# A change to a kernel

A Trainium2 kernel in raw Bass. Each change is traced through the code before it is run; then its result is given, and at the end why.

## The inputs

From the reference program:

~~~python
D_MODEL = 2048
BATCH = 1
SEQ = 512
DEPTH = 1
MLA_V_DIM = 128
MLA_HEADS = (D_MODEL // 2) // MLA_V_DIM
MLA_NOPE_DIM = 128
MLA_ROPE_DIM = 64
MLA_QK_DIM = MLA_NOPE_DIM + MLA_ROPE_DIM
Q_LORA_RANK = 512
KV_LORA_RANK = 512
ROPE_THETA = 10000.0
SWA_HEAD_DIM = 64
SWA_HEADS = (D_MODEL // 2) // SWA_HEAD_DIM
SWA_KV_HEADS = 2
SWA_GROUP = SWA_HEADS // SWA_KV_HEADS
WINDOW = 128
NUM_BUCKETS = 32
MAX_DISTANCE = 128
Q_BLOCK = 128
MIX_WIDTH = MLA_HEADS * MLA_V_DIM + SWA_HEADS * SWA_HEAD_DIM
D_FF = ((-(-8 * D_MODEL // 3)) + 255) // 256 * 256
IN_SIZES = (Q_LORA_RANK, KV_LORA_RANK, MLA_ROPE_DIM,
            SWA_HEADS * SWA_HEAD_DIM, SWA_KV_HEADS * SWA_HEAD_DIM, SWA_KV_HEADS * SWA_HEAD_DIM)
IN_WIDTH = sum(IN_SIZES)
RMS_EPS = 1e-6
NEG_INF = -1e30
kernel_name = "hymba_mla_swa_sink_t5_sandwich"
_drawn_inputs = setup_inputs
def setup_inputs(seed: int = 0) -> dict:
    key = jax.random.key(seed)
    ks = jax.random.split(key, 20)
    f32 = jnp.float32
    def w(k, shape, fan_in):
        return jax.random.normal(k, shape, f32) * fan_in ** -0.5
    def gain(k, shape):
        return 1.0 + 0.05 * jax.random.normal(k, shape, f32)
    x = jax.random.normal(ks[0], (BATCH, SEQ, D_MODEL), f32)
    positions = jnp.broadcast_to(jnp.arange(SEQ, dtype=jnp.int32)[None, :], (BATCH, SEQ))
    return {
        "x": x,
        "positions": positions,
        "g_mix_pre": gain(ks[1], (DEPTH, D_MODEL)),
        "w_in": w(ks[2], (DEPTH, D_MODEL, IN_WIDTH), D_MODEL),
        "g_cq": gain(ks[3], (DEPTH, Q_LORA_RANK)),
        "g_ckv": gain(ks[4], (DEPTH, KV_LORA_RANK)),
        "w_uq": w(ks[5], (DEPTH, Q_LORA_RANK, MLA_HEADS * MLA_QK_DIM), Q_LORA_RANK),
        "w_ukv": w(ks[6], (DEPTH, KV_LORA_RANK, MLA_HEADS * (MLA_NOPE_DIM + MLA_V_DIM)), KV_LORA_RANK),
        "sinks": 0.5 * jax.random.normal(ks[7], (DEPTH, SWA_HEADS), f32),
        "rel_bias": 0.5 * jax.random.normal(ks[8], (NUM_BUCKETS, SWA_HEADS), f32),
        "w_o": w(ks[9], (DEPTH, MIX_WIDTH, D_MODEL), MIX_WIDTH),
        "g_mix_post": gain(ks[10], (DEPTH, D_MODEL)),
        "g_ffn_pre": gain(ks[11], (DEPTH, D_MODEL)),
        "w_gate": w(ks[12], (DEPTH, D_MODEL, D_FF), D_MODEL),
        "w_up": w(ks[13], (DEPTH, D_MODEL, D_FF), D_MODEL),
        "w_down": w(ks[14], (DEPTH, D_FF, D_MODEL), D_FF),
        "g_ffn_post": gain(ks[15], (DEPTH, D_MODEL)),
    }
def setup_inputs(seed=0):
    import zlib
    import numpy as np
    out = dict(_drawn_inputs(seed))
    spreads = {}
    factors = {'sinks': 8.0}
    for name, (base, spread) in spreads.items():
        noise = np.random.default_rng([zlib.crc32(name.encode()), seed]).standard_normal(out[name].shape)
        drawn = base * np.exp(spread * noise) if base else spread * noise
        out[name] = __import__('jax').numpy.asarray(drawn.astype(out[name].dtype))
    for name, factor in factors.items():
        out[name] = (out[name] * factor).astype(out[name].dtype)
    return out
~~~

## The kernel

This version passes the check below. Parts that the changes do not touch are left out, as marked.

~~~python
import math
from contextlib import ExitStack
import numpy as np
import concourse.bass as bass
from concourse import mybir
F32 = mybir.dt.float32
F32R = mybir.dt.float32r
I32 = mybir.dt.int32
ALU = mybir.AluOpType
ACT = mybir.ActivationFunctionType
AX = mybir.AxisListType
P = 128
D = 2048
S = 512
DFF = 5632
TB = S // P
KD = D // P
# ... lines 18 to 20 left out
NOPE = 128
# ... lines 22 to 28 left out
EPS = 1e-6
NEG = -1e30
MLA_SCALE = 1.0 / math.sqrt(NOPE + ROPE)
# ... lines 32 to 40 left out
Q_SQ = [what for what, _, _ in IN_PANELS].index("sq")
Q_UNITS = Q_SQ + 2
# ... lines 43 to 71 left out
    half = NUM_BUCKETS // 2
# ... lines 73 to 81 left out
    half = ROPE // 2
    f = np.float32(ROPE_THETA) ** (-np.arange(half, dtype=np.float32) / np.float32(half))
    return np.tile(f.astype(np.float32), P // half)[:, None]
def build(nc, x, positions, g_mix_pre, w_in, g_cq, g_ckv, w_uq, w_ukv, sinks, rel_bias, w_o,
          g_mix_post, g_ffn_pre, w_gate, w_up, w_down, g_ffn_post, buckets, inv_freq, out):
    ctx = ExitStack()
    with ctx:
# ... lines 89 to 116 left out
        ssum, mean, root, y0, yy, cc_, rstd = (cols(TB) for _ in range(7))
        st = sb("st", 222, [P, 4, 6, 4])
        ss4 = sb("ss4", 222.375, [P, TB, 4])
        act_hi0 = sb("act_hi0", 54, [P, KD, S], F32R)
        act_lo0 = sb("act_lo0", 86, [P, KD, S], F32R)
        xin = sb("xin", 118, [P, TB, D])
        junk0 = sb("junk0", 150, [P, D])
# ... lines 124 to 130 left out
        rcol0 = sb("rcol0", 176, [P, TB, P])
# ... lines 132 to 145 left out
        sv_parts = sb("sv_parts", 194, [P, TB, 2, P], F32R)
# ... lines 147 to 154 left out
        vn = [sb("vn_hi", 86, [P, TB, 256], F32R), sb("vn_lo", 90, [P, TB, 256], F32R)]
# ... lines 156 to 166 left out
        mp = [sb(f"mp{b}", 170 + 8 * b, [P, TB, S]) for b in range(2)]
# ... lines 168 to 170 left out
        mixn = sb("mixn", 102, [P, 2, D])
        x1 = [sb(f"x1_{half}", kb, [P, 2, D]) for half, kb in enumerate((54, 86))]
        gpost = sb("gpost", 182, [P, D])
# ... lines 174 to 205 left out
        g_row = sb("g_row", 158, [P, D])
        junk6 = sb("junk6", 52, [P, 512])
        x1_row = [sb(f"x1_row{t}", kb, [P, D]) for t, kb in enumerate((126, 118, 134, 174))]
# ... lines 209 to 214 left out
        x1_dram = nc.dram_tensor("x1_dram", (TB, P, D), F32, kind="Internal").ap()
# ... lines 216 to 223 left out
        y_out = sem("y_out")
# ... lines 225 to 228 left out
        row_out = sem("row_out")
        rows_out = sem("rows_out")
        pos_in = sem("pos_in")
# ... lines 232 to 239 left out
        root_done = sem("root_done")
# ... lines 241 to 288 left out
        x1_in = [sem(f"x1_in{t}") for t in range(TB)]
# ... lines 290 to 292 left out
        link_s = sem("link_s")
        brow_ready = sem("brow_ready")
        gain_cols = sem("gain_cols")
        mean_done = sem("mean_done")
# ... lines 297 to 314 left out
        rstd_ready = sem("rstd_ready")
# ... lines 316 to 319 left out
        y_ready = sem("y_ready")
# ... lines 321 to 340 left out
        out_v = out[0].rearrange("(t p) n -> t p n", p=P)
# ... lines 342 to 358 left out
        def split_parts(q, slot):
# ... lines 360 to 369 left out
            for c0, w, a in ((0, NOPE, 0), (NOPE, ROPE, 2 * NOPE)):
                hi, lo = (k4(t, 384)[:, :, a:a + 2 * w].rearrange("p k (h n) -> p k h n", h=2)
                          for t in (whi[slot], low_part(q)))
                out_.append((hi, src[:, :, :, c0:c0 + w], lo))
# ... lines 374 to 384 left out
        PT_ZERO = slice(896, 1024)
# ... lines 386 to 396 left out
        def piece_cols(i):
            return slice(P * PIECES[i][0], P * PIECES[i][1])
        def split_hi(q, slot):
            if q >= Q_OUT:
                nc.scalar.wait_ge(o_in[(q - Q_OUT) % 3], 16 * ((q - Q_OUT) // 3 + 1))
            else:
                nc.scalar.wait_ge(raw_in[slot], q * 8 if slot == 0 else (q - 1) * 8 + 16)
                if q == Q_MLA:
                    nc.scalar.wait_ge(uq_in, 48)
            if not isinstance(q, int) or q >= 2:
                nc.scalar.wait_ge(used, q - 1)
            for dst, src, _ in split_parts(q, slot):
                last = nc.scalar.activation(dst, src, ACT.Copy)
            last.then_inc(hi_ready, 1)
        def split_lo(q, slot):
            nc.vector.wait_ge(hi_ready, q + 1)
            for hi, src, dst in split_parts(q, slot):
                last = nc.vector.tensor_tensor(dst, src, f(hi), ALU.subtract)
            last.then_inc(lo_ready, 1)
        def stat(u, kind):
            return st[:, u % 4, kind, :]
        MAXI, NEGM, SINKN, SINKE, TOTAL, RECI = range(6)
# ... lines 419 to 436 left out
        def panel_windows(q):
            if q < Q_UNITS:
                return ()
            return (UNITS + q - Q_KR + 3,) if q >= Q_KR - 1 else (2 * (q - Q_UNITS), 2 * (q - Q_UNITS) + 1)
# ... lines 441 to 491 left out
        def y_part(t, half):
            return ((y[5], y[4]), (y[6], y[3]))[t // 2][half][:, t % 2, :]
# ... lines 494 to 501 left out
        EXTRA = FIRST_PAIR[-2] // 2
        def forms_before(b):
            return 7 * b + max(0, b - EXTRA)
        def h_form(b, i):
            return forms_before(b) + i + (b >= EXTRA)
        STORE_AT = {(3, 2): 0, (4, 0): 1, (4, 3): 2, (5, 1): 3, (6, 0): 4, (6, 2): 5, (6, 3): 6}
        def hf(c, f_, j, h, t):
            if f_ < 6:
                part = hfs[f_][0][:, j, h, :]
            elif c == 0:
                part = hfs6_first[:, j, h, :]
            else:
                part = hfs[6][j // 2][:, j % 2, h, :]
            return part[:, P * t:P * t + P]
        def ring(r, n):
            if n < 14:
# ... lines 518 to 523 stand in the diff
            return (0, 5, 1, 2, 3, 4, 6) if b == 0 else (0, 1, 2, 3, 4, 5, 6)
        def unit_no(b, f_, v):
            return 28 * b + 4 * order(b).index(f_) + v_order(b, f_).index(v)
        def v_order(b, f_):
            return (2, 3, 0, 1) if (b, f_) == (0, 0) else (0, 1, 2, 3)
        def unit_place(u):
            if u < 2:
                return early_hi[u], early_lo[u]
            return unit_hi[u % 3], unit_lo[u % 3]
        def sums_before(b):
            return 8 * b - 4 if b else 0
        def t1_count(b, half):
            return (2, 1)[half] if b == 0 else sums_before(b) + half + 1
        def product_bank(b, f_):
            return pair_[(7 * b + order(b).index(f_)) % 4]
        def c_order(b):
# ... lines 540 to 570 left out
        def shared(t):
            return slice(0, 1024 if t < TB - 1 else 512)
# ... lines 573 to 578 left out
        def _(sp_):
# ... lines 580 to 585 left out
            def load_x(n):
                cols_n = slice(P * X_CHUNKS[n][0], P * X_CHUNKS[n][1])
                sp_.dma_start(xin[:, :, cols_n], x_cols[:, :, cols_n]).then_inc(x_in[n], 16)
            def load_piece(q, i):
                ks, c = slice(*PIECES[i]), IN_PANELS[q][2]
# ... lines 591 to 615 left out
            for p in range(PAIRS):
                q = Q_MLA + 2 * p
                if p == 0:
                    first = k4(raw[q % 2], 384)
                    for c0, w, a in ((192, 128, 128), (NOPE, ROPE, 256), (192 + NOPE, ROPE, 320), (0, 128, 0)):
                        if a == 128:
                            fetch(q, wuq_v[:, :, c0:c0 + w], first[:, :, a:a + w])
                        else:
                            sp_.dma_start(first[:, :, a:a + w], wuq_v[:, :, c0:c0 + w]).then_inc(uq_in, 16)
# ... lines 625 to 631 left out
            def load(b, what, half):
# ... lines 633 to 635 left out
                for w_v, c0 in ((wg_v, 0), (wu_v, 256)):
                    sp_.dma_start(w_place(b, what, half)[:, :, c0:c0 + 256],
                                  w_v[:, two, 4 * half:4 * half + 4, n0:n0 + 256]).then_inc(slot_in[slot][half], 16)
            for i in range(O_PANELS):
# ... lines 640 to 657 left out
                if i == 27:
                    sp_.wait_ge(x1_out, 32)
                    sp_.wait_ge(sumsq_x, 2 * TB)
# ... lines 661 to 702 left out
            sp_.wait_ge(x1_ready, TB)
# ... lines 704 to 746 left out
            for n in range(PLAIN + 3):
# ... lines 748 to 764 left out
                done = n - 3
                if done == 13:
                    sp_.wait_ge(d_done, 14)
                    fetch_w(1, 0, 1, 0, w_b21, b21_in)
                if done >= 0 and done // 7 % 2 and done // 14 + 1 < len(CHUNKS):
                    sp_.wait_ge(d_done, done + 1)
                    fetch_h(done // 14 + 1, done % 7)
                if done == PLAIN - 6:
                    sp_.wait_ge(d_done, done + 1)
                    forms_stored(FF_PAIRS)
                    sp_.dma_start(f(hf_a21[:, :, :, :]).rearrange("p j h n -> p j (h n)"),
                                  h_a21).then_inc(a21_in, 16)
                if done == PLAIN - 5:
                    sp_.wait_ge(d_done, done + 1)
                    sp_.dma_start(g_row[:, :], g_ffn_post.broadcast_to([P, D])).then_inc(g_row_in, 16)
            for n in range(PLAIN, FORMS):
# ... lines 781 to 792 stand in the diff
            def make(ins):
                n[0] += 1
                ins.then_inc(made, 1)
            make(nc.gpsimd.memset(ident[:, :], 0.0))
            make(nc.gpsimd.memset(turn, 1.0))
            make(nc.gpsimd.memset(ones[:, :], 1.0))
            pool.wait_ge(made, 3)
            make(nc.gpsimd.memset(relaug[NUM_BUCKETS:NUM_BUCKETS + 1, :], 1.0))
            pool.wait_ge(made, 4)
            make(nc.gpsimd.affine_select(out=ident[:, :], in_=ident[:, :], compare_op=ALU.not_equal, fill=1.0,
                                         base=0, pattern=[[-1, P]], channel_multiplier=1))
            for b in range(2):
                pool.wait_ge(made, 5 + b)
                make(nc.gpsimd.memset(turn[64 * b:64 * b + 32, :], -1.0))
            pool.wait_ge(made, 7)
            def add_squares(n, j):
# ... lines 809 to 811 left out
                nc.gpsimd.tensor_tensor(sq_sum[n][:, :], sq_sum[n][:, :], sqt[:, :], ALU.add).then_inc(sq_added, 1)
# ... lines 813 to 820 left out
            for u in range(UNITS):
# ... lines 822 to 826 left out
                nc.gpsimd.tensor_tensor(blk, blk, stat(u, RECI).unsqueeze(2).broadcast_to([P, 4, 256 - lo]),
                                        ALU.mult).then_inc(s_norm, 1)
# ... lines 829 to 847 left out
            def add_t2_to_b11(half):
# ... lines 849 to 851 left out
                nc.gpsimd.dma_start(w_slot[s1][half][:, :, :], w_slot[s2][half][:, :, :],
                                    accum_op=ALU.add).then_inc(t3_in[half], 16)
            def add_b21_to_t2(half):
# ... lines 855 to 858 left out
                nc.gpsimd.dma_start(w_slot[s2][half][:, :, :], w_slot[s1][half][:, :, :],
                                    accum_op=ALU.add).then_inc(t4_in[half], 16)
            pool.wait_ge(x_sum, S3_0)
            nc.gpsimd.dma_start(x_raw(1, 0), x_raw(6, 0), accum_op=ALU.add).then_inc(s1_in, 16)
# ... lines 863 to 865 left out
                add_b21_to_t2(half)
        @block.scalar
        def _(act):
            def copy_hi(dst, src, scale=None):
                if scale is None:
                    nc.scalar.activation(dst, src, ACT.Copy).then_inc(act_h, 1)
                else:
                    nc.scalar.activation(dst, src, ACT.Copy, scale=scale).then_inc(act_h, 1)
            def token_squares(src, junk, t0, t1):
                for t in range(t0, t1):
                    if sumsqs[0]:
                        act.wait_ge(sumsq_x, sumsqs[0])
                    nc.scalar.activation(junk[:, :], src[:, t, :], ACT.Square,
                                         accum_out=ssum[:, t:t + 1]).then_inc(sumsq_x, 1)
                    sumsqs[0] += 1
            sumsqs = [0]
# ... lines 882 to 887 stand in the diff
            for c in range(KD):
                if c in PIECE_AT:
                    q, i = PIECE_AT[c]
                    act.wait_ge(piece_in[q][i], 16)
                    nc.scalar.activation(whi[q][:, piece_cols(i)], raw[q][:, piece_cols(i)],
                                         ACT.Copy).then_inc((first_hi, first_hi, hi_ready)[i], 1)
                if c == 0:
                    act.wait_ge(gain_cols, 1)
                act.wait_ge(tr, c + 1)
                copy_hi(act_hi0[:, c, :], chunk_bank(c), gpre[:, c:c + 1])
            for n in range(4):
                act.wait_ge(x_in[n], 16)
            token_squares(xin, junk0, 0, 2)
            split_hi(2, 0)
            token_squares(xin, junk0, 2, TB)
            act.wait_ge(mean_done, 1)
            nc.scalar.activation(root[:, :], mean[:, :], ACT.Sqrt).then_inc(root_done, 1)
# ... lines 905 to 910 stand in the diff
            def split_queries_hi(j):
                act.wait_ge(taken, Q_SQ + j + 1)
                if j >= 4:
                    act.wait_ge(s_qk, 4 * (j // 2 - 1))
                for e in range(2):
                    rows = slice(64 * e, 64 * e + 64)
                    last = nc.scalar.activation(sq_parts[j // 2 % 2][rows, 2 * (j % 2) + e, :], sq[j % 2][rows, :],
                                                ACT.Copy)
                last.then_inc(q_hi, 1)
            def load_band(gh):
                act.dma_start(bias_t[gh % 2][:, :, :],
                              bass.AP(tensor=bias_all.tensor, offset=4 * gh * BIAS_W + 127,
                                      ap=[[16 * BIAS_W - 1, P], [BIAS_W, 4], [1, 256]])
                              ).then_inc(band_in[gh % 2], 16)
            def transposed_out(u):
# ... lines 926 to 930 left out
            def window(s):
# ... lines 932 to 939 left out
                if s < UNITS:
                    gh, _, n, lo = unit(s)
                    act.wait_ge(s_max, s + 1)
                    for hd in range(4):
                        nc.scalar.activation(sp[s % 4][:, hd, lo:256], sp[s % 4][:, hd, lo:256], ACT.Exp,
                                             bias=stat(s, NEGM)[:, hd:hd + 1], scale=SWA_SCALE,
# ... lines 946 to 960 left out
            def latent_root(n):
                act.wait_ge(mean_done, n + 2)
                nc.scalar.activation(root[:, :], mean[:, :], ACT.Sqrt).then_inc(root_done, 1)
            def latent_hi(n):
                for i in range(KL):
                    act.wait_ge(normed, KL * n + i + 1)
                    copy_hi(latent[n][0][:, i, :], craw[n][:, i, :])
            for q in range(Q_KR):
                what, j, _ = IN_PANELS[q]
                if q == Q_SQ:
                    act.wait_ge(rows_out, 16)
                    load_band(0)
                if q == Q_SQ + 1:
                    load_band(1)
                for s in panel_windows(q):
                    window(s)
                if what == "sq":
# ... lines 978 to 984 stand in the diff
                if q == 2:
                    act.wait_ge(angle_done, 1)
                    act.wait_ge(made, 7)
                    nc.scalar.activation(sin_t[:, :], ang[:, :], ACT.Sin, scale=turn).then_inc(sines, 1)
                    nc.scalar.activation(kk[:, :], ang[:, :], ACT.Sin, scale=0.5).then_inc(sines, 1)
                if q == LATENT_AT[0]:
                    latent_root(0)
                    latent_hi(0)
                if what == "sk":
                    act.wait_ge(taken, q + 1)
                    copy_hi(sk_parts[0][:, :, :], skd[:, :, :])
                if q == Q_SQ:
                    act.wait_ge(sv_t, 1)
                    copy_hi(sv_parts[:, :, :, 0:64], bank[4].rearrange("p (b g d) -> p b g d", b=TB, g=2))
            latent_root(1)
# ... lines 1000 to 1003 left out
            for half in range(2):
                a = slice(1024 * half, 1024 * half + 1024)
# ... lines 1006 to 1010 left out
            def exponentials(h):
                act.wait_ge(m_neg, h + 1)
                for i in range(TB):
                    blk = mp[h % 2][:, i, 0:P * (i + 1)]
                    nc.scalar.activation(blk, blk, ACT.Exp, bias=stat(h, NEGM)[:, i:i + 1],
                                         scale=MLA_SCALE, accum_out=stat(h, TOTAL)[:, i:i + 1]
# ... lines 1017 to 1039 left out
            for p in range(PAIRS):
                q, proj = Q_MLA + 2 * p, PROJ * p
                if p:
                    split_hi(q + 2, q % 2)
# ... lines 1044 to 1051 left out
                if p == 0:
                    copy_from(r_done, 2, kr[0][:, :], kraw[:, :])
                    split_hi(q + 2, q % 2)
# ... lines 1055 to 1061 left out
                split_hi(q + 3, (q + 1) % 2)
# ... lines 1063 to 1066 left out
                else:
                    mix_hi(3)
                    split_hi(Q_OUT + 2, Q_OUT % 2)
# ... lines 1070 to 1072 left out
                    split_hi(Q_OUT + 3, (Q_OUT + 1) % 2)
# ... lines 1074 to 1076 left out
            act.dma_start(gpost[:, :], g_mix_post.broadcast_to([P, D])).then_inc(gpost_in, 16)
# ... lines 1078 to 1087 left out
            def x_squares(t):
                act.wait_ge(x1_ready, t + 1)
                act.wait_ge(o_sq, 8 if t < 2 else 16)
                for h in range(2):
                    act.wait_ge(sumsq_x, TB + 2 * t + h)
                    nc.scalar.activation(junk5[:, :], x1[t // 2][:, t % 2, 1024 * h:1024 * h + 1024], ACT.Square,
                                         accum_out=ss4[:, t, h:h + 1]).then_inc(sumsq_x, 1)
            def x_copies(half, j):
                for kk in range(4 * j, 4 * j + 4):
# ... lines 1097 to 1100 left out
                    for e in range(2):
                        place = ((a11_raw(j), x_raw(4, j)), (x_raw(1, j), x_raw(6, j)))[half][e]
                        nc.scalar.activation(place[:, kk % 4, :], bank[4 + kk % 4][:, 256 * e:256 * e + 256], ACT.Copy,
                                             scale=gffn[:, 2 * kk + e:2 * kk + e + 1]).then_inc(x_scaled, 1)
# ... lines 1105 to 1119 left out
            for i in range(O_PANELS):
                half, g, j, cb, kg = o_panel(i)
                if 2 <= i < O_PANELS - 2:
                    split_hi(Q_OUT + i + 2, (Q_OUT + i) % 2)
# ... lines 1124 to 1126 left out
                if i == 16:
                    root_of(0, 2, 4)
# ... lines 1129 to 1154 left out
            def copy_p1(b):
# ... lines 1156 to 1158 left out
                else:
                    act.wait_ge(x1_out, 16 * TB)
                nc.scalar.activation(c_p1[:, :, :], product_bank(b, 0)[:, :, :], ACT.Copy).then_inc(p1_copied, 1)
            def silu(b, i):
# ... lines 1163 to 1165 left out
                nc.scalar.activation(c[:, 0, 0:256], c[:, 0, 0:256], ACT.Silu, scale=rstd[:, 2 * rows:2 * rows + 1])
                nc.scalar.activation(c[:, 1, 0:256], c[:, 1, 0:256], ACT.Silu,
                                     scale=rstd[:, 2 * rows + 1:2 * rows + 2]).then_inc(c_silu, 1)
            def take_ht(b, i):
# ... lines 1170 to 1172 left out
                else:
                    act.wait_ge(x1_out, 16 * TB)
# ... lines 1175 to 1195 left out
            root_of(2, 3, 5)
            first_units(0, 1, 2)
            root_of(3, 4, 6)
# ... lines 1199 to 1225 left out
            root_of(0, TB, 7)
# ... lines 1227 to 1296 left out
            def y_square(t, half, cb):
                if squared(t, half, cb) > 1:
                    act.wait_ge(y_sq, squared(t, half, cb) - 1)
                nc.scalar.activation(junk6[:, :], y_part(t, half)[:, 512 * cb:512 * cb + 512], ACT.Square,
# ... lines 1301 to 1318 left out
                    form_of_h_hi(ROUNDS - 1, n - 5)
            for n in range(PLAIN, FORMS):
                plain_hi(n)
            act.wait_ge(y_mixed, mixed(0, 0))
            y_square(0, 0, 0)
            y_square(1, 0, 0)
            act.wait_ge(y_mixed, mixed(0, 3))
            y_square(0, 1, 0)
            y_square(1, 1, 0)
            act.wait_ge(*evictions(PLAIN))
            y_square(0, 0, 1)
            y_square(1, 0, 1)
            act.wait_ge(y_mixed, mixed(0, 6))
            for half in range(2):
                y_square(2, half, 0)
                y_square(3, half, 0)
# ... lines 1335 to 1351 stand in the diff
            def link(ins):
                chain[0] += 1
                ins.then_inc(link_s, 1)
                dve.wait_ge(link_s, chain[0])
            def sub_lo(dst, src, hi):
                lows[0] += 1
                dve.wait_ge(act_h, lows[0])
                nc.vector.tensor_tensor(dst, src, f(hi), ALU.subtract).then_inc(act_l, 1)
            def scaled_lo(dst, src, g, hi):
                lows[0] += 1
                dve.wait_ge(act_h, lows[0])
                nc.vector.scalar_tensor_tensor(out=dst, in0=src, scalar=g, in1=f(hi), op0=ALU.mult,
                                               op1=ALU.subtract).then_inc(act_l, 1)
            lows = [0]
            def inverse_root(v, r, y, a, c, res):
                link(nc.vector.reciprocal(y, r))
                link(nc.vector.tensor_tensor(a, v, y, ALU.mult))
                link(nc.vector.tensor_tensor(a, a, y, ALU.mult))
                link(nc.vector.tensor_scalar(c, a, -0.5, 1.5, ALU.mult, ALU.add))
                return nc.vector.tensor_tensor(res, y, c, ALU.mult)
            dve.wait_ge(gains_mm, 1)
            nc.vector.tensor_copy(gpre, bank[7][:, 0:KD]).then_inc(gain_cols, 1)
            def norm_column(col, count):
                dve.wait_ge(sumsq_x, TB * count)
                nc.vector.tensor_scalar(mean, ssum, 1.0 / D, EPS, ALU.mult, ALU.add).then_inc(mean_done, 1)
                dve.wait_ge(root_done, (1, 7)[count - 1])
                link(inverse_root(mean, root, y0, yy, cc_, rstd))
                for t in range(TB):
                    last = nc.vector.tensor_scalar(col[:, t, :], ones[:, :], rstd[:, t:t + 1], None, ALU.mult)
# ... lines 1381 to 1383 left out
                nc.vector.tensor_copy(row[:, :], bank[4]).then_inc(rrow_ready, 1)
                dve.wait_ge(rrow_ready, count)
            for c in range(KD):
                if c in PIECE_AT:
                    q, i = PIECE_AT[c]
                    a = piece_cols(i)
                    dve.wait_ge((first_hi, first_hi, hi_ready)[i], piece_count(q, i))
                    nc.vector.tensor_tensor(wlo[q][:, a], raw[q][:, a], f(whi[q][:, a]),
                                            ALU.subtract).then_inc((first_lo, first_lo, lo_ready)[i], 1)
                scaled_lo(act_lo0[:, c, :], chunk_bank(c), gpre[:, c:c + 1], act_hi0[:, c, :])
            dve.wait_ge(cols_in, 32)
            link(nc.vector.tensor_scalar(sink_neg, sink, -1.0, None, ALU.mult))
            dve.wait_ge(gains_mm, 2)
            nc.vector.tensor_copy(gains[:, KD:], bank[5][:, KD:N_GAIN]).then_inc(gain_cols, 1)
            dve.wait_ge(bias_mm, 1)
            nc.vector.tensor_scalar(brow[:, :], bank[6][0:16, 0:BIAS_W], 1.0 / SWA_SCALE, None,
# ... lines 1400 to 1408 stand in the diff
                link(nc.vector.tensor_scalar(kk[:, :], kk[:, :], MAGIC, None, ALU.subtract))
                link(nc.vector.tensor_scalar(kh[:, :], kk[:, :], 1.0 / 2048, MAGIC, ALU.mult, ALU.add))
                link(nc.vector.tensor_scalar(kh[:, :], kh[:, :], MAGIC, None, ALU.subtract))
                link(nc.vector.scalar_tensor_tensor(out=kk[:, :], in0=kh[:, :], scalar=-2048.0, in1=kk[:, :],
                                                    op0=ALU.mult, op1=ALU.add))
            def angles():
                for c in two_pi_pieces():
                    link(nc.vector.scalar_tensor_tensor(out=ang[:, :], in0=kh[:, :], scalar=-2048.0 * c,
                                                        in1=ang[:, :], op0=ALU.mult, op1=ALU.add))
                    link(nc.vector.scalar_tensor_tensor(out=ang[:, :], in0=kk[:, :], scalar=-c, in1=ang[:, :],
                                                        op0=ALU.mult, op1=ALU.add))
                nc.vector.tensor_scalar(ang[:, :], ang[:, :], 3.1415925, -3.1415925, ALU.min,
                                        ALU.max).then_inc(angle_done, 1)
            def latent_mean(n):
                dve.wait_ge(sumsq_c, n + 1)
                nc.vector.tensor_scalar(mean, latent_bank(n)[:, 0:TB], 1.0 / LORA, EPS, ALU.mult,
                                        ALU.add).then_inc(mean_done, 1)
            def latent_columns(n):
                dve.wait_ge(mean_done, n + 2)
                dve.wait_ge(root_done, n + 2)
                link(inverse_root(mean, root, y0, yy, cc_, rstd))
                for t in range(TB):
                    last = nc.vector.tensor_scalar(rcol0[:, t, :], ones[:, :], rstd[:, t:t + 1], None, ALU.mult)
                last.then_inc(lcol_ready, 1)
            def latent_norm(n):
                dve.wait_ge(lrow_mm, n + 1)
                for i in range(KL):
                    nc.vector.scalar_tensor_tensor(out=craw[n][:, i, :], in0=craw[n][:, i, :],
                                                   scalar=(gcq, gckv)[n][:, i:i + 1], in1=latent_row(n),
                                                   op0=ALU.mult, op1=ALU.mult).then_inc(normed, 1)
# ... lines 1439 to 1441 left out
            def split_queries_lo(j):
                dve.wait_ge(q_hi, j + 1)
                for e in range(2):
                    rows, other = slice(64 * e, 64 * e + 64), slice(64 - 64 * e, 128 - 64 * e)
# ... lines 1446 to 1449 left out
            def value_add(u):
                gh, _, n, _ = unit(u)
                dve.wait_ge(s_low, u + 1)
                for e in range(2):
                    high, low = (t[0:64, 256 * e:256 * e + 256].rearrange("p (c n) -> p c n", c=2)
                                 for t in (bank[7], pv_low))
                    c0 = 2 * (gh % 2)
                    last = nc.vector.tensor_tensor(mix_s[gh // 2][64 * e:64 * e + 64, c0:c0 + 2, P * n:P * n + P],
                                                   high, low, ALU.add)
                last.then_inc(s_out, 1)
            def reciprocal_of(u):
                dve.wait_ge(s_exp, u + 1)
                link(nc.vector.tensor_tensor(stat(u, MAXI), stat(u, TOTAL), stat(u, SINKE), ALU.add))
                nc.vector.reciprocal(stat(u, RECI), stat(u, MAXI)).then_inc(s_reci, 1)
            def window(s):
                if s < UNITS:
# ... lines 1466 to 1471 left out
                    for hd in range(4):
                        scores = score_bank(hd).rearrange("p (e k) -> p e k", e=2)[:, hd % 2, lo:256]
                        last = nc.vector.tensor_tensor_reduce(
                            sp[s % 4][:, hd, lo:256], scores, bias_t[gh % 2][:, hd, lo:256], 1.0, -3e38,
                            ALU.add, ALU.max, stat(s, MAXI)[:, hd:hd + 1])
                    link(last)
                    heads = slice(4 * gh, 4 * gh + 4)
                    nc.vector.scalar_tensor_tensor(out=stat(s, NEGM), in0=stat(s, MAXI), scalar=-SWA_SCALE,
                                                   in1=sink_neg[:, heads], op0=ALU.mult,
                                                   op1=ALU.min).then_inc(s_max, 1)
                    dve.wait_ge(s_max, s + 1)
                    nc.vector.tensor_tensor(stat(s, SINKN), stat(s, NEGM), sink[:, heads],
                                            ALU.add).then_inc(s_sink, 1)
# ... lines 1485 to 1494 left out
            def rotate(src, n, a, b, dst):
                link(nc.vector.tensor_tensor(a[:, :], src, cos_t[:, :], ALU.mult))
                dve.wait_ge(r_swap, 64 * (n + 1))
                link(nc.vector.tensor_tensor(b[:, :], b[:, :], sin_t[:, :], ALU.mult))
                nc.vector.tensor_tensor(dst[:, :], a[:, :], b[:, :], ALU.add).then_inc(r_done, 1)
            def first_values_lo(half):
                dve.wait_ge(*((ukv_hi, 1), (hi_ready, Q_UKV + 1))[half])
                slot, a = Q_UKV % 2, slice(1024 * half, 1024 * half + 1024)
# ... lines 1503 to 1509 left out
            for q in range(N_IN):
                what, j, _ = IN_PANELS[q]
                b = in_bank(q)
                if q == Q_KR:
                    latent_mean(1)
                    split_lo(Q_MLA, Q_MLA % 2)
                    latent_columns(1)
                    latent_norm(1)
                for i, s in enumerate(panel_windows(q)):
                    window(s)
                    if i == 0 and q < Q_KR:
                        split_lo(q + 1, (q + 1) % 2)
# ... lines 1522 to 1528 left out
                def take(dst, rows=slice(0, P)):
                    return nc.vector.tensor_tensor(dst, b[rows, :], rrow0[rows, :], ALU.mult)
                dve.wait_ge(used, q + 1)
                if what in ("ckv", "cq"):
                    take(craw[("cq", "ckv").index(what)][:, j, :]).then_inc(taken, 1)
                elif what == "kr":
                    link(take(kr_low[0:64, :], slice(64, 128)))
                    link(take(kraw[0:64, :], slice(0, 64)))
                    nc.vector.tensor_tensor(kraw[64:128, :], kraw[0:64, :], kr_low[0:64, :], ALU.add)
                    nc.vector.tensor_tensor(kraw[0:64, :], kraw[0:64, :], kr_low[0:64, :],
                                            ALU.add).then_inc(taken, 1)
                elif what == "sk":
                    for i in range(4):
                        g, e = i // 2, i % 2
                        last = take(skd[64 * e:64 * e + 64, g, :], slice(64 * g, 64 * g + 64))
                    last.then_inc(taken, 1)
                elif what == "sv":
                    take(svt[:, :]).then_inc(taken, 1)
                else:
                    if j == 0:
# ... lines 1549 to 1555 stand in the diff
                if q == 2:
                    angles()
                if q == 3:
                    dve.wait_ge(sines, 2)
                    link(nc.vector.tensor_tensor(kk[:, :], kk[:, :], kk[:, :], ALU.mult))
                    link(nc.vector.tensor_scalar(cos_t[:, :], kk[:, :], -2.0, 1.0, ALU.mult, ALU.add))
                if q == LATENT_AT[0]:
                    latent_mean(0)
                    latent_columns(0)
                    latent_norm(0)
                    latent_lo(0)
                if what == "sk":
                    sub_lo(sk_parts[1][:, :, :], skd[:, :, :], sk_parts[0][:, :, :])
                if q == Q_SQ:
                    sub_lo(sv_parts[:, :, :, 64:128], bank[4].rearrange("p (b g d) -> p b g d", b=TB, g=2),
                           sv_parts[:, :, :, 0:64])
            def maxima(h):
# ... lines 1573 to 1576 left out
                for i in range(TB):
                    w = P * (i + 1)
                    dve.wait_ge(m_qk, 4 * h + i + 1)
                    nc.vector.tensor_tensor_reduce(
                        mp[h % 2][:, i, 0:w], bank[i][:, 0:w], tri[:, 384 - P * i:512], 1.0, -3e38,
                        ALU.add, ALU.max, stat(h, MAXI)[:, i:i + 1]).then_inc(m_max, 1)
                dve.wait_ge(m_max, 4 * h + 4)
                nc.vector.tensor_scalar(stat(h, NEGM), stat(h, MAXI), -MLA_SCALE, None,
                                        ALU.mult).then_inc(m_neg, 1)
            def probabilities(h):
                dve.wait_ge(m_exp, 4 * h + 4)
                link(nc.vector.reciprocal(stat(h, RECI), stat(h, TOTAL)))
                for i in range(TB):
                    blk = mp[h % 2][:, i, 0:P * (i + 1)]
                    nc.vector.tensor_scalar(blk, blk, stat(h, RECI)[:, i:i + 1], None,
                                            ALU.mult).then_inc(m_norm, 1)
# ... lines 1593 to 1601 left out
            for p in range(PAIRS):
                q = Q_MLA + 2 * p
                if p:
                    split_lo(q + 2, q % 2)
# ... lines 1606 to 1617 left out
                for hh in range(2):
                    rows, other = slice(64 * hh, 64 * hh + 64), slice(64 - 64 * hh, 128 - 64 * hh)
                    sub_lo(qr[hh][other, :], t_a[rows, :], qr[hh][rows, :])
                if p == 0:
                    sub_lo(kr[1][:, :], kraw[:, :], kr[0][:, :])
                    split_lo(q + 2, q % 2)
# ... lines 1624 to 1633 left out
                split_lo(q + 3, (q + 1) % 2)
# ... lines 1635 to 1638 left out
                else:
                    mix_lo(3)
                    split_lo(Q_OUT + 2, Q_OUT % 2)
                    mix_lo(0)
                    split_lo(Q_OUT + 3, (Q_OUT + 1) % 2)
            def group_rstd(t0, t1, n_squares, n_root, n_rstd, meanwhile):
                c = slice(t0, t1)
                dve.wait_ge(o_sq, n_squares)
                link(nc.vector.tensor_reduce(ssum[:, c], ss4[:, c, :], AX.X, ALU.add))
                nc.vector.tensor_scalar(mean[:, c], ssum[:, c], 1.0 / D, EPS, ALU.mult,
                                        ALU.add).then_inc(mean_done, 1)
                meanwhile()
                dve.wait_ge(root_done, n_root)
                inverse_root(mean[:, c], root[:, c], y0[:, c], yy[:, c], cc_[:, c],
                             rstd[:, c]).then_inc(rstd_ready, 1)
                dve.wait_ge(rstd_ready, n_rstd)
            def mix_take(half, cb, t):
                dve.wait_ge(o_sq, mix_squared(half, cb, t))
                nc.vector.tensor_tensor(mixn[:, t, 512 * cb:512 * cb + 512], o_block(half, cb, t),
                                        gpost[:, 512 * cb:512 * cb + 512], ALU.mult).then_inc(o_taken, 1)
            def residual(t):
# ... lines 1660 to 1662 left out
                nc.vector.scalar_tensor_tensor(out=x1[half][:, t % 2, :], in0=mixn[:, t % 2, :],
                                               scalar=rstd[:, t:t + 1], in1=x1[half][:, t % 2, :], op0=ALU.mult,
                                               op1=ALU.add).then_inc(x1_ready, 1)
            def x_sum_of(which):
# ... lines 1667 to 1672 left out
                elif which == S1_1:
                    dve.wait_ge(x_sum, S3_1)
                    last = nc.vector.tensor_tensor(a21, a21, a22, ALU.add)
# ... lines 1676 to 1682 left out
            def x_form_lo(f_, j=0):
# ... lines 1684 to 1687 left out
                else:
                    a = slice(4 * j, 4 * j + 4)
# ... lines 1690 to 1699 left out
            def weight_sum(b, form, half):
                s1, s2, s3 = (w_slot[slot][half][:, :, :] for slot in slots(b))
                t1 = w_early[:, :, :] if (b, half) == (0, 1) else s2
                if form == 1:
                    dve.wait_ge(*loaded(b, "b11", half))
                    dve.wait_ge(*loaded(b, "b12", half))
                    nc.vector.tensor_tensor(t1, t1, s1, ALU.subtract).then_inc(g_sum, 1)
                elif form == 2:
# ... lines 1708 to 1712 left out
                    a, c = (s3, t1) if b else (t1, s3)
# ... lines 1714 to 1724 left out
            for i in range(2, O_PANELS - 2):
                half, g, j, cb, kg = o_panel(i)
                split_lo(Q_OUT + i + 2, (Q_OUT + i) % 2)
# ... lines 1728 to 1742 left out
            def c_sum(b, k):
# ... lines 1744 to 1753 left out
                nc.vector.tensor_tensor(dst, a, product_bank(b, f_)[:, :, :],
                                        ALU.subtract if turned else ALU.add).then_inc(c_added, 1)
            def gate(b, i):
                c, rows, _ = h_block(i)
                dve.wait_ge(c_silu, 4 * b + i + 1)
                for t in range(2):
                    last = nc.vector.scalar_tensor_tensor(
                        out=c[:, t, 0:256], in0=c[:, t, 256:512], scalar=rstd[:, 2 * rows + t:2 * rows + t + 1],
                        in1=c[:, t, 0:256], op0=ALU.mult, op1=ALU.mult)
                last.then_inc(c_gated, 1)
            def form_of_h_sum(b, k):
# ... lines 1765 to 1775 left out
                dst, a, c, op = ((s3, a11, a21, ALU.subtract), (a21, a21, a22, ALU.add), (s2, a22, s3, ALU.subtract),
# ... lines 1777 to 1828 left out
            dve.wait_ge(sumsq_x, 3 * TB)
            link(nc.vector.tensor_reduce(ssum, ss4[:, :, 0:2], AX.X, ALU.add))
            nc.vector.tensor_scalar(mean, ssum, 1.0 / D, EPS, ALU.mult, ALU.add).then_inc(mean_done, 1)
# ... lines 1832 to 1839 left out
            dve.wait_ge(root_done, 7)
            inverse_root(mean, root, y0, yy, cc_, rstd).then_inc(x_rstd, 1)
# ... lines 1842 to 1931 left out
            def product_add(n):
# ... lines 1933 to 1935 left out
                nc.vector.tensor_tensor(a, a, pair_[product_pair(n)][:, :, :], ALU.add).then_inc(d_added, 1)
            def combine(cb, k):
# ... lines 1938 to 1944 left out
                nc.vector.tensor_tensor(y_of(a, cb), y_of(a, cb), y_of(b, cb), ALU.add).then_inc(y_mixed, 1)
            def block_add(q):
# ... lines 1947 to 1949 left out
                nc.vector.tensor_tensor(a, a, pair_[product_pair(PLAIN + q)][:, :, :], ALU.add).then_inc(d_added, 1)
            def row_add(t, half):
                dve.wait_ge(d_done, PLAIN + 2 + 2 * (t - 2) + half + 1)
                a = y_part(t, half)[:, 512:1024]
                nc.vector.tensor_tensor(a, a, pair_[product_pair(PLAIN + 2 + half)][:, t - 2, :],
                                        ALU.add).then_inc(d_added, 1)
            def y_times_gain(t, half, cb):
                dve.wait_ge(y_sq, squared(t, half, cb))
                a = y_part(t, half)[:, cb * 512:cb * 512 + 512]
                g = g_row[:, half * 1024 + cb * 512:half * 1024 + cb * 512 + 512]
                nc.vector.tensor_tensor(a, a, g, ALU.mult).then_inc(gained, 1)
# ... lines 1961 to 1992 left out
                combine(0, k)
            dve.wait_ge(g_row_in, 16)
            block_add(0)
            for half in range(2):
                y_times_gain(0, half, 0)
                y_times_gain(1, half, 0)
            for k in range(4, 7):
                combine(0, k)
            y_times_gain(0, 0, 1)
            y_times_gain(1, 0, 1)
            block_add(1)
            for half in range(2):
                y_times_gain(2, half, 0)
                y_times_gain(3, half, 0)
            def y_rstd(t0, t1, n_squares, n_root, n_rstd, n_gained, meanwhile):
# ... lines 2008 to 2027 stand in the diff
                        y_times_gain(t, half, 1)
            y_rstd(0, 2, squared(1, 1, 1), 8, 4, 12, lambda: late_gains(0, 2, (1,)))
            row_add(2, 0)
            y_residual(0)
            y_residual(1)
            row_add(2, 1)
            y_rstd(2, 3, squared(2, 1, 1), 9, 5, 14, lambda: late_gains(2, 3, (0, 1)))
            row_add(3, 0)
            y_residual(2)
            late_gains(3, 4, (0,))
            row_add(3, 1)
            y_rstd(3, 4, squared(3, 1, 1), 10, 6, 16, lambda: late_gains(3, 4, (1,)))
            y_residual(3)
        @block.tensor
        def _(pe):
# ... lines 2043 to 2052 left out
            def x_transpose(c):
# ... lines 2054 to 2057 left out
                for t in range(TB):
# ... lines 2059 to 2071 left out
            def norm_row(col, count):
                pe.wait_ge(rcol_ready, count)
                for t in range(TB):
# ... lines 2075 to 2103 left out
            def latent_sum(n):
# ... lines 2105 to 2108 left out
                for t in range(TB):
# ... lines 2110 to 2113 left out
            def latent_rows(n):
                pe.wait_ge(lcol_ready, n + 1)
                for t in range(TB):
                    last = nc.tensor.transpose(latent_row(n)[:, P * t:P * t + P], rcol0[:, t, :], ident[:, :])
                last.then_inc(lrow_mm, 1)
            def window(s):
                if s < UNITS:
# ... lines 2121 to 2123 left out
                    if s == 0:
                        pe.wait_ge(mean_done, 2)
# ... lines 2126 to 2128 left out
                    keys = slice(P * n - P + lo, P * n + P)
# ... lines 2130 to 2161 left out
            for q in range(2, N_IN):
# ... lines 2163 to 2187 left out
                if q == Q_SQ:
                    pe.wait_ge(taken, Q_SQ)
                    for t in range(TB):
# ... lines 2191 to 2202 left out
            def queries(p, hh):
# ... lines 2204 to 2206 left out
                elif hh == 0:
                    pe.wait_ge(mean_done, 3)
# ... lines 2209 to 2211 left out
                for k in range(KL):
                    c0 = NOPE * hh
                    last = three(bank[1 + hh], (hi[:, k, c0:c0 + P], lo[:, k, c0:c0 + P]),
                                 (cq[0][:, k, :], cq[1][:, k, :]), k == 0, k == KL - 1)
                last.then_inc((m_proj, used)[hh], 1)
            def keys_of(p, hh):
                hi, lo = k4(whi[Q_UKV % 2]), k4(low_part(Q_UKV + 2 * p))
                for k in range(KL):
                    c0 = 256 * hh
                    last = three(bank[hh], (hi[:, k, c0:c0 + P], lo[:, k, c0:c0 + P]),
# ... lines 2222 to 2231 left out
            def scores(h):
                p, hh = h // 2, h % 2
                done = N_KR + PER_PAIR * p if p else N_CKV
                for i in (range(TB) if hh else (0, 1, 3, 2)):
# ... lines 2236 to 2247 left out
                for i in range(TB):
# ... lines 2249 to 2266 left out
            def values(h):
# ... lines 2268 to 2275 left out
                for j, n in enumerate((1, 2, 3, 3)):
# ... lines 2277 to 2281 left out
                    last = three(value_bank(h)[:, 512 - w:512], [vn[m][:, j, P * hh:P * hh + P] for m in range(2)],
                                 pt, j == 0, j == TB - 1)
# ... lines 2284 to 2474 left out
def kernel(**inputs):
# ... lines 2476 to 2484 left out
    out = nc.dram_tensor("out_dram", (1, S, D), F32, kind="ExternalOutput").ap()
# ... lines 2486 to 2488 left out
~~~

## The check

Each version is built for the chip and then run in the instruction-level simulator with its race detector on. The run must end, and the outputs must be finite and agree with the reference within bounds. A version can fail by a data race, a semaphore race, a deadlock, NaN or inf, wrong values, a read of memory that it has not written, or a refusal by the build. The simulator fills memory that was never written with NaN and refuses most reads of bytes that still belong to an earlier tile. The race detector takes semaphore waits and drains, with what follows from them, as order. Queue order serves between TensorE's matmuls and transposes, except in the row-tile case below; on another engine it does not order a compute instruction's write after an earlier compute instruction's read, whatever the distance. It also counts as data races, when nothing orders them, two engines on one PSUM bank and 32-partition quadrant, reads included; two matmuls from different row tiles of one tiling mode into one bank and quadrant; and two Pool instructions in which different Q7 cores both read or both write the same 16 partitions, the cores being counted from each operand's start partition. A wait on an engine's compute instruction covers its earlier compute instructions. Most reads of SBUF or PSUM bytes last written under another tensor's name are refused, padding included.

## Change 1, to the kernel above

~~~diff
--- before.py
+++ after.py
@@ -518,6 +518,8 @@
                 half = 2 * (n % 2)
                 return r[n % 4 // 2][:, half:half + 2, :]
             return r[(n + 3) % 4][:, 0:CHUNKS[n // 14], :]
+        def y_pieces(t):
+            return ((0, 512), (512, 1024)) if t == TB - 1 else ((0, 1024),)
         def xf(f_, h, kk, t):
             return (xf_hi, xf_lo)[h][f_][:, kk, P * t:P * t + P]
         def order(b):
@@ -781,12 +783,16 @@
                 t = (1, 3, 0, 2)[n - PLAIN]
                 sp_.wait_ge(d_lo, n + 1)
                 sp_.dma_start(x1_row[t][:, :], x1_dram[t]).then_inc(x1_in[t], 16)
-            for t in range(TB):
+            for t in range(TB - 1):
                 for half in range(2):
                     sp_.wait_ge(y_ready, 2 * t + half + 1)
                     a = slice(1024 * half, 1024 * half + 1024)
                     sp_.dma_start(out_v[t][:, a], x1_row[t][:, a]).then_inc(y_out, 16)
-            sp_.wait_ge(y_out, 16 * 2 * TB)
+            for piece in (1, 3):
+                sp_.wait_ge(y_ready, 2 * (TB - 1) + piece + 1)
+                a = slice(512 * piece, 512 * piece + 512)
+                sp_.dma_start(out_v[TB - 1][:, a], x1_row[TB - 1][:, a]).then_inc(y_out, 16)
+            sp_.wait_ge(y_out, 16 * (2 * (TB - 1) + 4))
         @block.gpsimd
         def _(pool):
             n = [0]
@@ -882,6 +888,9 @@
             def root_of(t0, t1, n):
                 act.wait_ge(mean_done, n)
                 nc.scalar.activation(root[:, t0:t1], mean[:, t0:t1], ACT.Sqrt).then_inc(root_done, 1)
+            def y_root_of(t0, t1, n):
+                act.wait_ge(mean_done, n)
+                nc.scalar.activation(root[:, t0:t1], mean[:, t0:t1], ACT.Sqrt, scale=-1.0).then_inc(root_done, 1)
             act.dma_start(gpre_rows[:, :], g_mix_pre[0].rearrange("(c p) -> c p", p=P)).then_inc(gpre_in, 16)
             act.wait_ge(made, 3)
             nc.scalar.activation(ss4[:, 0, 0:1], ones[:, 0:1], ACT.Copy)
@@ -905,6 +914,7 @@
             act.wait_ge(brow_ready, 1)
             act.dma_start(pos_i[:, :], positions.broadcast_to([P, S])).then_inc(pos_in, 16)
             act.dma_start(bias_row, brow[:, :]).then_inc(row_out, 16)
+            split_hi(3, 1)
             act.wait_ge(row_out, 16)
             act.dma_start(bias_all, bias_row.rearrange("h w -> (h w)").unsqueeze(0)
                           .broadcast_to([P, 16 * BIAS_W])).then_inc(rows_out, 16)
@@ -978,7 +988,7 @@
                     split_queries_hi(j)
                 if what == "ckv":
                     latent_square(q)
-                if q > 0:
+                if q > 1:
                     split_hi(q + 2, q % 2)
                 if what == "cq":
                     latent_square(q)
@@ -1335,17 +1345,21 @@
             act.wait_ge(*evictions(PLAIN + 1))
             y_square(0, 1, 1)
             y_square(1, 1, 1)
-            root_of(0, 2, 8)
+            y_root_of(0, 2, 8)
             act.wait_ge(*evictions(PLAIN + 2))
             y_square(2, 0, 1)
             act.wait_ge(*evictions(PLAIN + 3))
             y_square(2, 1, 1)
-            root_of(2, 3, 9)
+            y_root_of(2, 3, 9)
             act.wait_ge(*evictions(PLAIN + 4))
             y_square(3, 0, 1)
             act.wait_ge(*evictions(PLAIN + 5))
             y_square(3, 1, 1)
-            root_of(3, 4, 10)
+            y_root_of(3, 4, 10)
+            for piece in (0, 2):
+                act.wait_ge(y_ready, 2 * (TB - 1) + piece + 1)
+                a = slice(512 * piece, 512 * piece + 512)
+                act.dma_start(out_v[TB - 1][:, a], x1_row[TB - 1][:, a]).then_inc(y_out, 16)
         @block.vector
         def _(dve):
             chain = [0]
@@ -1400,9 +1414,11 @@
                                     ALU.mult).then_inc(brow_ready, 1)
             split_lo(2, 0)
             norm_column(rcol0, 1)
+            split_lo(3, 1)
             take_norm_row(rrow0, 1)
             def turns():
                 dve.wait_ge(pos_in, 16)
+                dve.wait_ge(row_out, 16)
                 link(nc.vector.tensor_copy(ang[:, :], pos_i[:, :]))
                 link(nc.vector.tensor_scalar(ang[:, :], ang[:, :], invf, None, ALU.mult))
                 link(nc.vector.tensor_scalar(kk[:, :], ang[:, :], 1.0 / TWO_PI, MAGIC, ALU.mult, ALU.add))
@@ -1549,7 +1565,7 @@
                         dve.wait_ge(act_l, N_CQ + 1)
                     take(sq[j % 2][:, :]).then_inc(taken, 1)
                     split_queries_lo(j)
-                if 0 < q < Q_UNITS - 1:
+                if 1 < q < Q_UNITS - 1:
                     split_lo(q + 2, q % 2)
                 if q == 1:
                     turns()
@@ -2008,20 +2024,27 @@
                 c = slice(t0, t1)
                 dve.wait_ge(y_sq, n_squares)
                 link(nc.vector.tensor_reduce(ssum[:, c], ss4[:, c, :], AX.X, ALU.add))
-                nc.vector.tensor_scalar(mean[:, c], ssum[:, c], 1.0 / D, EPS, ALU.mult,
+                nc.vector.tensor_scalar(mean[:, c], ssum[:, c], -4.0 / D, -4.0 * EPS, ALU.mult,
                                         ALU.add).then_inc(mean_done, 1)
                 meanwhile()
                 dve.wait_ge(root_done, n_root)
-                inverse_root(mean[:, c], root[:, c], y0[:, c], yy[:, c], cc_[:, c],
-                             rstd[:, c]).then_inc(rstd_ready, 1)
+                link(nc.vector.reciprocal(y0[:, c], root[:, c]))
+                for t in range(t0, t1):
+                    one = slice(t, t + 1)
+                    link(nc.vector.scalar_tensor_tensor(out=yy[:, one], in0=mean[:, one], scalar=y0[:, one],
+                                                        in1=y0[:, one], op0=ALU.mult, op1=ALU.mult))
+                nc.vector.scalar_tensor_tensor(out=rstd[:, c], in0=yy[:, c], scalar=3.0, in1=y0[:, c],
+                                               op0=ALU.add, op1=ALU.mult).then_inc(rstd_ready, 1)
                 dve.wait_ge(rstd_ready, n_rstd)
                 dve.wait_ge(gained, n_gained)
             def y_residual(t):
                 dve.wait_ge(x1_in[t], 16)
                 for half in range(2):
-                    dst = x1_row[t][:, half * 1024:half * 1024 + 1024]
-                    nc.vector.scalar_tensor_tensor(out=dst, in0=y_part(t, half), scalar=rstd[:, t:t + 1], in1=dst,
-                                                   op0=ALU.mult, op1=ALU.add).then_inc(y_ready, 1)
+                    for c0, c1 in y_pieces(t):
+                        dst = x1_row[t][:, half * 1024 + c0:half * 1024 + c1]
+                        nc.vector.scalar_tensor_tensor(out=dst, in0=y_part(t, half)[:, c0:c1],
+                                                       scalar=rstd[:, t:t + 1], in1=dst,
+                                                       op0=ALU.mult, op1=ALU.add).then_inc(y_ready, 1)
             def late_gains(t0, t1, halves_):
                 for t in range(t0, t1):
                     for half in halves_:
~~~

### Trace

1. Hunks in order.
- `y_pieces(t)`: new helper, two 512-column pieces for t = 3, one 1024 piece otherwise.
- SP tail: t = 0..2 stored as before, pieces 1 and 3 of t = 3 stored by SP, final `y_out` total changed.
- ACT `y_root_of`: Sqrt with `scale=-1.0`, on `mean`, `root`, `root_done`.
- ACT prologue: `split_hi(3, 1)` placed before `act.wait_ge(row_out, 16)`.
- ACT panel loop: `if q > 1` for the in-loop split.
- ACT tail: three `y_root_of` calls, and two output DMAs (pieces 0 and 2).
- DVE prologue: `split_lo(3, 1)` between `norm_column` and `take_norm_row`. `turns()` gains a wait on `row_out`.
- DVE panel loop: `1 < q < Q_UNITS - 1`.
- `y_rstd`: new algebra over `mean, y0, yy, rstd`. `y_residual` loops over `y_pieces`.

2. Output counts. `y_residual(0..2)` each do two `.then_inc(y_ready, 1)`, giving 1..6. `y_residual(3)` runs half 0 pieces (0,512), (512,1024), then half 1, giving 7, 8, 9, 10. SP for t = 0 waits 1, 2; for t = 2 waits 5, 6; for piece 1 waits 2*3+1+1 = 8; for piece 3 waits 10. ACT waits 7 for piece 0 and 9 for piece 2. Piece p covers columns 512p to 512p+512. Count 7 is columns 0:512, 8 is 512:1024, 9 is 1024:1536, 10 is 1536:2048. Each wait matches its writer.

3. Is every output byte stored once, and is the end covered? SP issues 6 + 2 DMAs and ACT issues 2, each adding 16, so `y_out` ends at 160. SP waits `16 * (2 * (TB - 1) + 4)` = 16*10 = 160. Two queues share the semaphore, but the only printed wait needs the full total, so no partial mixture of increments can satisfy it. The Trainium skill's DMA page warns of a shared semaphore passing early on an intermediate count; here no intermediate count is waited for.

4. Could ACT's new DMA read `x1_row[3]` before its residual? `act.wait_ge(y_ready, 7)` or 9 follows the DVE write, and DVE itself waits `x1_in[t]` first. DVE pieces written meanwhile (8 while piece 0 is read) are disjoint columns. The ACT DMAs follow `y_root_of(3, 4, 10)`. DVE reaches `y_residual(3)` after `root_done` 10, which that root supplies, so no cycle exists. An ACT DMA from SBUF to DRAM is legal.

5. Algebra. With m = ssum/D + EPS, `mean` holds ssum*(-4/D) - 4*EPS = -4m. Sqrt(-1 * -4m) = 2√m, a non-negative argument. y0 = 1/(2√m) approximately. yy = (mean*y0)*y0 = -4m*y0². rstd = (yy + 3)*y0. The old step with y = 2*y0 gave y*(1.5 - 0.5*m*y²) = 2*y0*(1.5 - 2*m*y0²) = y0*(3 - 4*m*y0²). These are identical. A sample m = 1: y0 = 0.5, yy = -1, rstd = 1.

6. Does anything else see the negated mean? The changed formula is in `y_rstd`, and all three roots it waits on (8, 9, 10) are `y_root_of`. `root_of(0, TB, 7)` and earlier roots still pair with positive means from `group_rstd` and the printed x-norm code. The columns are 0:2, 2:3, 3:4, so every column is rewritten before it is read.

7. Hazards in the new chain. The reciprocal is linked. For (0, 2) the loop runs t = 0 and t = 1, each with `link`, so both columns of `yy` are complete before the last op reads `yy[:, 0:2]`. Operands are [P,1] out, in0, scalar and in1, all fp32 in SBUF; the last op takes immediate 3.0. The small tiles come from `cols(TB)` on all partitions, so quadrants agree. The write of `rstd` is followed by `dve.wait_ge(rstd_ready, n_rstd)` before `y_residual`. Earlier DVE readers of `rstd` are covered by the links, which wait on a later DVE instruction. ACT's Silu readers of rstd lie before the y stage. DVE's write of `mean` for the next group touches other columns than the root ACT may be reading. Fewer links only change `chain[0]`, which is counted in code.

8. `hi_ready` order. After panels 0 and 1 (count 2), `split_hi(2, 0)` gives 3, then `split_hi(3, 1)` gives 4. In the loop, q = 0 and q = 1 now do none, and q = 2 does `split_hi(4, 0)` giving 5. DVE `split_lo(3, 1)` waits `hi_ready` 4 and `split_lo(4, 0)` waits 5. No panel is lost or repeated; `lo_ready` keeps the same order.

9. Can the early split deadlock? ACT waits `raw_in[1]` at (3-1)*8+16 = 32 and `used` at 2. The `used` 2 means panels 0 and 1 are finished on PE. Their operands come from pieces and from the KD loop on ACT and DVE, all earlier than the new split. PE's norm row needs `rcol_ready`, produced by DVE's `norm_column`, and that needs `root_done` 1, issued by ACT before the split. `brow_ready` is incremented by DVE before `split_lo(2, 0)`. So if PE places its bias, gain or norm-row work before the second `used`, its printed producers are ahead of the new waits. PE `for q in range(2, N_IN)` begins after panels 0 and 1. The exact PE and SP lines are left out; the printed lines show no cycle.

10. Is overwriting `whi[1]` or the low part safe while PE reads panel 1? ACT waits `used` 2 before its write. DVE waits `hi_ready` 4, whose producer followed that wait, so the low write is ordered too. Loading of the next raw slot follows the split counts; its fetch lines are left out.

11. What did the moved split carry? Before, ACT passed `act.wait_ge(row_out, 16)` and then split 3, so DVE's wait on `hi_ready` 4 ordered the `bias_row` DMA's read of `brow` before `turns()`. Now that edge is gone, since the split precedes the wait. If `ang`, `kk` or `kh` share bytes with `brow`, a race would follow; `turns()` now has `dve.wait_ge(row_out, 16)` before its first write. That restores the edge. `pos_in` is still waited separately.

12. The same old edge also put ACT's `latent_square(0)`, and possibly that of panel 1, before `turns()`. Does `turns()` overwrite what they touch? Its printed writes are `ang`, `kk`, `kh`. The placement of these and the body of `latent_square` are left out, so an overlap cannot be shown. The later `split_lo(4, 0)` at q = 2 still waits `hi_ready` 5, after ACT's q = 1 work, and precedes `angles()`.

13. Does `split_lo(3, 1)` before `take_norm_row` disturb `rrow0`? `take_norm_row` copies bank 4 after PE's row; the split only delays that copy. The first `take` that uses `rrow0` comes after `dve.wait_ge(rrow_ready, count)`. ACT's split waits for nothing from that row in the printed code.

14. Weighing. The riskiest change is the early split, which drops the transitive `row_out` edge; `dve.wait_ge(row_out, 16)` closes it, and the `used` wait protects the slot. Counts for `y_ready` and `y_out` match, and the new root formula equals the old. The residual doubt is hidden placement behind the lost edge from ACT's latent squares. The forecast is a pass.

Verdict before the run: it passes the check (chance of passing: 84 in 100).

### Result

The version passed the check. It also gave the right result on a Trainium2 chip.

## Why change 1 passed

A near version failed with a data race:

~~~text
RaceCondition: Single-core race (core 0)
WRITE(ang_75) without proper synchronization with prior op READ(brow_71) that updates row_out to 16, but this WRITE only waited on row_out >= 0. The prior op is SDMA packets on HWDGE queue of Activation (qActDynamicHW) engines 0,1,2,3,4,5,6,7,8,9,10,11,12,13,14,15 (#2 on engine 0).
Prior Instruction I-1323 : ACT DMACopy out=[dt.float32@bias_row_set:[[384, 16], [1, 384]]] in=[dt.float32@brow_71_set:[[384, 16], [1, 384]]] queue=qActDynamicHW mode=Copy oob_is_err=True cce_op=AluOpType.bypass single_packet=False ant_dge_precooked=True  update:S[row_out]+=16
[cut]
~~~

From that version to this one:

~~~diff
--- before.py
+++ after.py
@@ -1419,4 +1419,5 @@
             def turns():
                 dve.wait_ge(pos_in, 16)
+                dve.wait_ge(row_out, 16)
                 link(nc.vector.tensor_copy(ang[:, :], pos_i[:, :]))
                 link(nc.vector.tensor_scalar(ang[:, :], ang[:, :], invf, None, ALU.mult))
~~~

The place most likely to break is the `split_hi(3, 1)` and `split_lo(3, 1)` pair moved into the prologue. ACT's DMA `act.dma_start(bias_row, brow[:, :])` reads `brow` and adds 16 to `row_out`. Later DVE runs `turns()`, whose first write is `ang`.

In the kernel before the change, ACT passed `act.wait_ge(row_out, 16)` and only then, at q = 1, ran the split of panel 3. DVE's `split_lo` of that panel waited on `hi_ready` 4 before `turns()`, so the write to `ang` was ordered after the DMA's read. The change puts ACT's split ahead of its `row_out` wait, so `hi_ready` 4 no longer carries that order.

The near version lacks only `dve.wait_ge(row_out, 16)`. Its message names the pair: WRITE(ang_75) against READ(brow_71), with the write having "only waited on row_out >= 0". The placements of `ang` and `brow` are not printed, but the message shows that they conflict. The present version restores the edge directly.

The deciding rule is in the message and in the stated check: order comes from semaphore waits and drains, and what follows from them. The Trainium skill agrees that a DMA's data movement is finished only at its full increment of 16. The other risks close in the code: `y_out` totals 160, and (-4m*y0² + 3)*y0 equals the old root step.

The trace in hindsight. The forecast was right. Step 11 decided it: it found the order that the moved split used to carry and the wait that replaces it, and it did so without knowing that `ang` and `brow` overlap, which the near version's message now shows. Steps 9, 10 and 12 rested partly on left-out lines: the PE and SP code, the fetches, and the body and placement of `latent_square`. The pass settles for the checker that the early split causes no deadlock and that no race arises from the latent squares' lost order. The version also gave the right result on the chip.

To carry over. When a split or other signalling step is moved ahead of a semaphore wait on its engine, list every later access on other engines that relied on its increment to imply that wait, and check that each still comes behind a wait on the DMA's full count, on its own engine or through what follows from one elsewhere.
